# A change to a kernel

A Trainium2 kernel in raw Bass. Each change is traced through the code before it is run; then its result is given, and at the end why.

## The inputs

From the reference program:

~~~python
D_MODEL = 1024
BATCH = 1
SEQ = 512
DEPTH = 1
CHUNK = 64
N_META = 16
Q_BLOCK = 128
EPS = 1e-6
ROPE_THETA = 10000.0
CONV_W = 256
CONV_K = 3
MLA_HEADS = 8
QK_NOPE = 64
QK_ROPE = 32
QK_HEAD = QK_NOPE + QK_ROPE
V_HEAD = 64
MLA_W = MLA_HEADS * V_HEAD
Q_RANK = 256
KV_RANK = 128
RET_HEADS = 4
RET_HEAD = 64
RET_W = RET_HEADS * RET_HEAD
D_MIX = CONV_W + MLA_W + RET_W
IN_SPLITS = (CONV_W, CONV_W, CONV_W, CONV_W, Q_RANK, KV_RANK, QK_ROPE, MLA_W, RET_W, RET_W, RET_W, RET_W)
D_IN = int(np.sum(IN_SPLITS))
IN_OFFSETS = tuple(int(o) for o in np.cumsum(IN_SPLITS)[:-1])
MIX_WIDTH = D_MODEL
ATTN_WIDTH = MIX_WIDTH // 2
CONV_WIDTH = MIX_WIDTH - ATTN_WIDTH
HEAD_DIM = 64
N_HEADS = ATTN_WIDTH // HEAD_DIM
DILATED_PATTERNS = ((128, 1), (512, 4), (2048, 16))
CONV_KERNEL = 31
N_EXPERTS = 16
CAPACITY_FACTOR = 2
D_FF_EXPERT = 2816
NEG_INF = -1e30
IN_COLS = 3 * ATTN_WIDTH + 2 * CONV_WIDTH
_drawn_inputs = setup_inputs
def setup_inputs(seed=0):
    out = dict(first_inputs(seed))
    for name, value in second_inputs(seed + 1).items():
        if name != "x":
            out[name + "_2"] = value
    return out
def setup_inputs(seed=0):
    import zlib
    import numpy as np
    out = dict(_drawn_inputs(seed))
    spreads = {}
    factors = {'conv_b': 5.803,
     'q_a_norm': 8.0,
     'kv_a_norm': 6.714,
     'q_norm': 8.0,
     'k_norm': 8.0,
     'ret_norm': 3.117,
     'norm1_g_2': 4.703,
     'q_norm_g_2': 8.0,
     'k_norm_g_2': 8.0,
     'conv_dw_b_2': 5.858,
     'conv_ln_g_2': 13.539,
     'conv_ln_b_2': 8.0,
     'norm2_g_2': 4.129}
    for name, (base, spread) in spreads.items():
        noise = np.random.default_rng([zlib.crc32(name.encode()), seed]).standard_normal(out[name].shape)
        drawn = base * np.exp(spread * noise) if base else spread * noise
        out[name] = __import__('jax').numpy.asarray(drawn.astype(out[name].dtype))
    for name, factor in factors.items():
        out[name] = (out[name] * factor).astype(out[name].dtype)
    return out
~~~

## The kernel

This version passes the check below. Parts that the changes do not touch are left out, as marked.

~~~python
from contextlib import ExitStack
import numpy as np
import concourse.bass as bass
from concourse import mybir
F32 = mybir.dt.float32
U32 = mybir.dt.uint32
ALU = mybir.AluOpType
ACT = mybir.ActivationFunctionType
AX = mybir.AxisListType
P = 128
D = 1024
KD = D // P
S = 512
NT = S // P
META = 16
LT = S + META
# ... lines 17 to 19 left out
QH, NOPE, ROPE, VH, MH = 96, 64, 32, 64, 8
RH, RD = 4, 64
C_CX, C_CB, C_CC, C_CZ, C_Q, C_KR, C_RQ, C_RV = 0, 256, 512, 768, 1024, 1408, 1952, 2464
H2, HD = 8, 64
TAPS, PAD = 31, 15
SH, CG_W = 4, 32
# ... lines 26 to 41 left out
TOTAL = 53200 + (16384 - SCRATCH) // 4
# ... lines 43 to 58 left out
    at = 0
# ... lines 60 to 70 left out
    at = 0
# ... lines 72 to 85 left out
        self.arena, self.at, self.end = arena, at, end
# ... lines 87 to 91 left out
class Own:
    def __init__(self, eng, sem):
        self.eng, self.sem, self.n = eng, sem, 0
    def __call__(self, ins):
        ins.then_inc(self.sem, 1)
# ... lines 97 to 100 left out
def build(nc, x, meta, wd, w_uq, w_ukv, w_router, w1, w3, w2, prm, ident_d, tab_d, iota_d, mask_d, out):
    with ExitStack() as ctx:
        A = ctx.enter_context(nc.sbuf_tensor("arena", [P, TOTAL], F32))
        PS = ctx.enter_context(nc.psum_tensor("PS", [P, 8, 512], F32))
        PF = PS[:, :, :].rearrange("p b c -> p (b c)")
        def sem(name):
            return ctx.enter_context(nc.semaphore(name))
        X = A[:, XOFF:XOFF + NT * D].rearrange("p (t d) -> p t d", t=NT)
        sm = Carve(A, SMALL, TOTAL)
# ... lines 110 to 139 left out
        c1 = Carve(A, 0, WS)
        UT = c1(KD * LT).rearrange("p (k c) -> p k c", k=KD)
        YT = A[:, 0:KD * S].rearrange("p (k c) -> p k c", k=KD)
# ... lines 143 to 159 left out
        UPW = A[:, PRE_AT:PRE_AT + 2 * 768 + 1024]
# ... lines 161 to 167 left out
        KT = c1(MH * LT).rearrange("p (h c) -> p h c", h=MH)
# ... lines 169 to 172 left out
        SD = [A[:, QK0:QK0 + 1792], BUFA[:, 0:1792], A[:, c1.at - 2048:c1.at - 256], A[:, BUFA_AT + 1792:BUFA_AT + 3584]]
        SCZ = A[:, QK0 + 1792:QK0 + 2816]
        RSQ = [BUFA[:, 0:512], BUFA[:, 512:1024]]
        RVAR = [BUFA[:, 1024:1536], BUFA[:, 1536:2048]]
        RFAC = [A[:, QK0:QK0 + 512], A[:, QK0 + 512:QK0 + 1024]]
        RTMP = A[:, QK0 + 1024:QK0 + 1536]
        PB = [BUFA[:, LT * i:LT * (i + 1)] for i in range(4)] + [A[:, QK0 + LT * i:QK0 + LT * (i + 1)] for i in range(2)]
        PT = [a.rearrange("p (f c) -> p f c", f=2) for a in (A[:, QK0 + 2 * LT:QK0 + 2 * LT + 1024], SCR)]
        PM0 = QK0 + 2 * LT + 1024
        PM = [A[:, PM0 + P * i:PM0 + P * (i + 1)] for i in range(2)]
        PTM = A[:, PM0 + 256:PM0 + 384]
        VM = A[:, PM0 + 384:PM0 + 896]
        KRG = c1(160).rearrange("p (t c) -> p t c", t=5)
        REP = c1(P)
        c2 = Carve(A, KD * LT, YT2_AT)
        U2f = c2(2048)
        U2 = [U2f[:, 0:D], U2f[:, D:2 * D]]
        UT2 = c2(KD * S).rearrange("p (k c) -> p k c", k=KD)
        CU2 = c2(4 * CW).rearrange("p (b c) -> p b c", b=4)
        CA = c2(4 * S).rearrange("p (b c) -> p b c", b=4)
        SCB = [c2(512), c2(512)]
        LV, LY, LA = c2(512), c2(512), c2(512)
        XN, XT1, XT2, XSQ = c2(512), c2(512), c2(512), c2(512)
        V2 = c2(NT * 512)
        QT2, KT2 = (c2(4 * S).rearrange("p (j c) -> p j c", j=4) for _ in range(2))
        SM = [A[:, 512 * i:512 * (i + 1)] for i in range(6)]
# ... lines 199 to 204 stand in the diff
        RG += [c2(RW) for _ in range(2)]
        DWD = [PT2.rearrange("p f c -> p (f c)"), c2(1024), U2f[:, 0:1024], U2f[:, 1024:2048]]
        LSQ = U2f.rearrange("p (b c) -> p b c", b=4)
        RING = [A[:, i * 2 * FF:(i + 1) * 2 * FF] for i in range(PAIRS)]
        PRE_IN = [A[:, WS:WS + FF], A[:, PRE_AT:PRE_AT + FF]]
        W2R = A[:, W2_AT:W2_AT + 2 * RH2].rearrange("p (h j c) -> p h j c", h=2, j=FJ)
        H2N = A[:, WS + WSLOT:WS + WSLOT + NT * D].rearrange("p (t d) -> p t d", t=NT)
        ca = Carve(A, WS, WS + WSLOT)
        S1, HH = ca(FH), ca(FH)
        HHJ = HH.rearrange("p (c j) -> p j c", j=FJ)
        HT = ca(FJ * P).rearrange("p (j c) -> p j c", j=FJ)
        cb = Carve(A, TB, TOTAL)
        SEL = cb(NT * CAP).rearrange("p (t c) -> p t c", t=NT)
        cb_g = cb.at
        G = cb(S)
        XE = cb(KD * CAP).rearrange("p (k c) -> p k c", k=KD)
        JUNK = A[:, cb_g:cb_g + D]
        YE = cb(512)
        XT = cb(512)
        H2TF = cb(D)
        H2T = H2TF.rearrange("p (k c) -> p k c", k=KD)
        AB = cb(S).rearrange("p (t c) -> p t c", t=NT)
        TRI = cb(P)
        CNT = cb(4 * NT).rearrange("p (t c) -> p t c", t=NT)
# ... lines 229 to 234 left out
        WSL = [A[:, WS + i * WSLOT:WS + (i + 1) * WSLOT] for i in range(2)]
# ... lines 236 to 240 left out
        dwd_ready tap_done conv_psum f2_psum b_exp b_one b_sig cu_done z_psum z_sq z_ms z_rs z_free zr_ready zT_psum zT_evac v_evac s2_psum nm2_ready
        p2_done pt2_psum pt2_evA pv2_psum ps2_ready yt2_evac cv_done ln_sum mean_psum cen_done lsq_done
        var_psum lv_ready lrs_done ly_ready y2_done op2_psum xo2_done h2n_ready h2T_psum h2T_ready lg_psum
        lg_sub lg_exp aff_ready ab_ready abT_psum cnt_done rank_done gates_ready sel_ready aux_ready gx_psum idg_psum idg_ready xt_ready xT_psum xe_ready s1_done hh_done
        ring_used ht_psum ht_evD ht_evA ye_ready sc_psum sc_add sc_copy out_done act_own dve_own gp_own""".split()
        s = {n: sem(n) for n in names}
        x_in = [sem(f"x_in{i}") for i in range(5)]
        ws_in = [sem(f"ws_in{i}") for i in range(2)]
        rg_in = [sem(f"rg_in{b}") for b in range(4)]
        ring_in = [sem(f"ring_in{i}") for i in range(PAIRS)]
        tail_in = [sem(f"tail_in{i}") for i in range(2)]
        pre_in = [sem(f"pre_in{i}") for i in range(2)]
        half_in = x_in[0:4]
        def place(m, first):
            return m if first and m < PRE else m - 1
        def landed(i, v, first):
            return v * 16 if i % PAIRS == PAIRS - 1 or first and i < PAIRS else v * 16 + 16
        ws_level, level = [], [0, 0]
        for g, (_, parts) in enumerate(GROUPS):
            level[g % 2] += 16 * len(parts)
            ws_level.append(level[g % 2])
        released = {0: ("lat_psum", 3), 1: ("sil_psum", 2), 2: ("e_psum", 5), 3: ("sil_psum", 6), 4: ("f_psum", 4),
                    5: ("f_psum", 8), 6: ("op_psum", 7), 7: ("op_psum", 8), 8: ("f2_psum", 4), 9: ("f2_psum", 8),
                    10: ("z_psum", 4), 11: ("z_psum", 8), 12: ("z_psum", 12)}
        def group(g):
            n = sum(c for _, c in GROUPS[g][1])
            return WSL[g % 2][:, 0:KD * n].rearrange("p (k c) -> p k c", k=KD)
        def score_banks(i):
            t = TURNS[i // MH]
# ... lines 270 to 275 stand in the diff
        def toks(t):
            return (t * P, P) if t < NT else (S, META)
        def ucol(t):
            return META + t * P if t < NT else 0
        UTX = UT[:, :, META:LT]
        LAT0 = META + 256
        block = ctx.enter_context(nc.Block())
        @block.sync
        def _(sp):
            def load_group(g):
                if g >= 2:
                    name, v = released[g - 2]
                    sp.wait_ge(s[name], v)
                at = 0
                for c, n in GROUPS[g][1]:
                    sp.dma_start(group(g)[:, :, at:at + n],
                                 wd[GROUPS[g][0]].rearrange("(k p) c -> p k c", p=P)[:, :, c:c + n]).then_inc(ws_in[g % 2], 16)
                    at += n
            sp.dma_start(X[:, 0, :], x[0:P, :]).then_inc(x_in[0], 16)
            sp.dma_start(ident, ident_d).then_inc(s["cst_in"], 16)
            for t in range(1, NT):
                sp.dma_start(X[:, t, :], x[t * P:(t + 1) * P, :]).then_inc(x_in[t], 16)
                if t == 1:
                    sp.dma_start(prm_s[:, 0:PRM_FIRST], prm[:, 0:PRM_FIRST]).then_inc(s["prm_in"], 16)
                    load_group(0)
# ... lines 301 to 325 left out
            sp.wait_ge(s["yt2_evac"], 4)
# ... lines 327 to 374 left out
        def _(gp):
# ... lines 376 to 399 left out
            gp.tensor_tensor(SQ[:, 0:512], SQ[:, 0:512], SQ[:, 512:1024], ALU.add).then_inc(s["gp_ready"], 1)
# ... lines 401 to 407 left out
            own(gp.tensor_scalar(tq_a, tq_a, HD ** -0.5, None, ALU.mult))
            own(gp.tensor_scalar(tq_b, tq_b, HD ** -0.5, None, ALU.mult))
# ... lines 410 to 419 left out
            def add_blocks(src, ready):
                for j in range(1, 4):
                    gp.wait_ge(s[ready], j + 1)
                    i = gp.tensor_tensor(LA, src[:, 0, :] if j == 1 else LA, src[:, j, :], ALU.add)
# ... lines 424 to 431 left out
        def _(act):
# ... lines 433 to 455 left out
            def rv_out(t):
                _, n = toks(t)
                act.wait_ge(s["rv_psum"], t + 1)
                act.activation(KR[0:n, t, :], PS[0:n, t % 2, 0:32], ACT.Copy)
                act.activation(RV[0:n, t * 256:(t + 1) * 256], PS[0:n, t % 2, 32:288], ACT.Copy).then_inc(s["rv_evac"], 1)
# ... lines 461 to 470 left out
            act.activation(MV, PS[:, 2, 0:288], ACT.Copy).then_inc(s["part_copy"], 1)
            rv_out(3), rv_out(4)
            act.wait_ge(s["lat_rstd"], 1)
            def evac(t):
# ... lines 475 to 480 left out
                if t < NT:
                    q = PS[:, 3:5, 0:384]
                    act.activation(QTOK[t % 2].rearrange("p (b c) -> p b c", b=2), q, ACT.Copy, scale=rstd[:, t:t + 1])
# ... lines 484 to 486 left out
                act.activation(KTOK[t % 2][0:n, :].rearrange("p (h c) -> p h c", h=MH)[:, :, 0:NOPE], kv[:, :, 0:NOPE], ACT.Copy, scale=r)
                act.activation(QSQ[0:n, 768:1280].rearrange("p (h c) -> p h c", h=MH), kv[:, :, 0:NOPE], ACT.Square, scale=r)
                act.activation(V1[0:n, t * 512:(t + 1) * 512].rearrange("p (h c) -> p h c", h=MH), kv[:, :, NOPE:128], ACT.Copy,
# ... lines 490 to 497 left out
            def qT_out(t):
                act.wait_ge(s["qT_psum"], t + 1)
                for f in range(2):
                    i = act.activation(QT[0:QH, 4 * f:4 * f + 4, t * P:(t + 1) * P],
                                       PS[0:QH, f, :].rearrange("p (h c) -> p h c", h=4), ACT.Copy, scale=prm_c("qn")[0:QH, :])
                i.then_inc(s["qT_evac"], 1)
            def rrT_out(t):
# ... lines 505 to 507 left out
                if t < NT:
                    act.activation(RQT[:, :, c:c + n], ps[:, 0:2, :], ACT.Copy)
                act.activation(RKT[:, :, c:c + n], ps[:, 2:4, 0:n], ACT.Copy).then_inc(s["rrT_evac"], 1)
# ... lines 511 to 535 left out
            act.activation(MR, PS[:, 4, 0:256], ACT.Copy).then_inc(s["part_copy"], 1)
            sil_exp(4), sil_sig(4), rrT_out(3), sil_exp(5), rrT_out(4), sil_sig(5)
            def conv_copy(b):
                act.wait_ge(s["f_psum"], 5 + 2 * b)
                act.activation(CU1[:, b, :].rearrange("p (h c) -> p h c", h=2), PS[:, 2:4, 0:LH], ACT.Copy).then_inc(s["cc_evac"], 1)
# ... lines 541 to 560 left out
            def pt_out(n):
# ... lines 562 to 565 left out
                act.activation(PT[n % 2][:, :, 0:c], PS[:, 4:6, 0:c], ACT.Copy).then_inc(s["pt_evac"], 1)
# ... lines 567 to 588 left out
            def zT_out(i):
# ... lines 590 to 592 left out
                act.activation(dst[:, :, t * P:(t + 1) * P], PS[:, i % 2, :].rearrange("p (j c) -> p j c", j=4), ACT.Copy)\
                    .then_inc(s["zT_evac"], 1)
            for i in range(2 * NT):
# ... lines 596 to 600 left out
                rsqrt_seed(rs[i % 2][:, 0:8], ms[i % 2][:, 0:8], 1.0 / HD).then_inc(s["z_rs"], 1)
# ... lines 602 to 608 left out
                    act.wait_ge(s["lv_ready"], 1)
                    own(act.activation(LY, LV, ACT.Ln))
                    own.settle()
                    act.activation(LY, LY, ACT.Exp, scale=-0.5).then_inc(s["lrs_done"], 1)
            def ln_exp(j):
                act.wait_ge(s["ly_ready"], j + 1)
                if j >= 2:
                    act.wait_ge(s["y2_done"], j - 1)
                act.activation(SCB[j % 2], CA[:, j, :], ACT.Exp, scale=-1.0).then_inc(s["sil_exp"], 1)
            def ln_sig(j):
                act.wait_ge(s["sil_one"], 9 + j)
                own(act.activation(SCB[j % 2], SCB[j % 2], ACT.Ln))
                own.settle()
                act.activation(SCB[j % 2], SCB[j % 2], ACT.Exp, scale=-1.0).then_inc(s["sil_sig"], 1)
            def v_out(t):
                act.wait_ge(s["z_psum"], 2 * NT + 1 + t)
                act.activation(V2[:, t * 512:(t + 1) * 512], PS[:, 4 + t % 4, :], ACT.Copy).then_inc(s["v_evac"], 1)
            ln_exp(0), ln_exp(1), ln_sig(0), ln_sig(1)
            zT_out(2 * NT - 1)
            ln_exp(2), v_out(0), ln_exp(3), ln_sig(2), ln_sig(3)
            for t in range(1, NT - 1):
                v_out(t)
            def probs2(i):
                act.wait_ge(s["nm2_ready"], i + 1)
                act.activation(SM[i % 6], SM[i % 6], ACT.Exp, scale=-1.0, bias=nmax[:, i % 4:i % 4 + 1],
# ... lines 634 to 645 stand in the diff
                if n == 0:
# ... lines 647 to 653 stand in the diff
            def h2n_out(t):
                act.activation(H2N[:, t, :].rearrange("p (k q) -> p k q", k=KD), X[:, t, :].rearrange("p (q k) -> p k q", k=KD), ACT.Copy, scale=rstd[:, t:t + 1]).then_inc(s["h2n_ready"], 1)
            for t in range(NT):
                if t == NT - 1:
                    act.wait_ge(s["op2_psum"], 7)
                    h2n_out(0), h2n_out(1), h2n_out(2)
                act.wait_ge(s["xo2_done"], 2 * t + 2)
                own(act.activation(JUNK, X[:, t, :], ACT.Square, accum_out=stat[:, t:t + 1]))
                own.settle()
                rsqrt_seed(rstd[:, t:t + 1], stat[:, t:t + 1], 1.0 / D).then_inc(s["ustat"], 1)
                if t < NT - 1:
                    act.wait_ge(s["part_psum"], 3 + t)
                    act.activation(LGQ, PS[:, 7, P:2 * P], ACT.Copy).then_inc(s["part_copy"], 1)
                act.wait_ge(s["lg_sub"], t + 1)
                act.activation(AEX[:, t, :], PS[:, 7, t * E:(t + 1) * E], ACT.Exp, scale=rstd[:, t:t + 1], bias=NMX[:, t:t + 1],
                               accum_out=ESUM[:, t:t + 1]).then_inc(s["lg_exp"], 1)
            h2n_out(NT - 1)
            act.preload_act_table(ACT.Silu)
            def gather_copy(e, halves):
                w = 512 // halves
                for a in range(halves):
                    act.wait_ge(s["gx_psum"], 2 * e + (a + 1) * (3 - halves))
                    act.activation(XT[:, a * w:(a + 1) * w], PS[:, 7 - a, 0:w], ACT.Copy).then_inc(s["xt_ready"], 3 - halves)
            def expert(e, first, last_one):
                act.wait_ge(s["ring_used"], e * CHUNKS + KD)
# ... lines 679 to 684 left out
                act.activation(HT[:, 0:4, :], PF[:, 0:4 * P].rearrange("p (j c) -> p j c", j=4), ACT.Copy).then_inc(s["ht_evA"], 1)
                if last_one:
                    for n in LAST_ACT:
                        act.wait_ge(s["sc_psum"], e * (2 * NT) + n + 1)
                        act.activation(X[:, n // 2, n % 2 * 512:n % 2 * 512 + 512], PS[:, LAST_BANK[n], :], ACT.Copy).then_inc(s["sc_copy"], 1)
# ... lines 690 to 695 left out
        def _(dve):
            own = Own(dve, s["dve_own"])
            def refine(y, sums, inv_n, have_v=None, signal=None):
                n, w = y.shape
                v, a = var[0:n, 0:w], newt[0:n, 0:w]
                if have_v is None:
                    own(dve.tensor_scalar(v, sums, inv_n, EPS, ALU.mult, ALU.add))
# ... lines 703 to 706 left out
                i = dve.scalar_tensor_tensor(y, a, 1.5, y, ALU.add, ALU.mult)
# ... lines 708 to 751 left out
            own(dve.tensor_scalar(var[:, 0:4], PS[:, 7, 32:36], 1.0 / 256, EPS, ALU.mult, ALU.add))
            own(dve.tensor_scalar(var[:, 4:8], PS[:, 7, 36:40], 1.0 / 128, EPS, ALU.mult, ALU.add))
            own(dve.tensor_scalar(var[0:META, 8:9], PS[0:META, 7, 40:41], 1.0 / 128, EPS, ALU.mult, ALU.add))
# ... lines 755 to 759 left out
            own(dve.tensor_reduce(krs, KRQ, AX.X, ALU.add))
# ... lines 761 to 765 left out
            own(dve.tensor_tensor(KRG, KRQ, KRT, ALU.add))
            def reduce_heads(t):
# ... lines 768 to 772 left out
                own(dve.tensor_reduce(m[0:n, 8:16], QSQ[0:n, 768:1280].rearrange("p (h c) -> p h c", h=MH), AX.X, ALU.add))
                if t < NT:
                    own(dve.tensor_reduce(m[:, 0:8], QSQ[:, 0:768].rearrange("p (h c) -> p h c", h=MH), AX.X, ALU.add))
                own.settle()
                dve.tensor_scalar(m[0:n, 8:16], m[0:n, 8:16], krs[0:n, t:t + 1], None, ALU.add).then_inc(s["ms_ready"], 1)
            def apply_heads(t):
# ... lines 779 to 784 left out
                if t < NT:
# ... lines 786 to 798 left out
                    dve.tensor_tensor(q[:, :, 64:96], t1, t2, ALU.add).then_inc(s["q_ready"], 1)
# ... lines 800 to 810 left out
            def rotate(t):
# ... lines 812 to 827 left out
                dve.tensor_tensor(t1, t1, t2, ALU.add).then_inc(s["rr_ready"], 1)
            def silu_one(i, e):
                dve.wait_ge(s["sil_exp"], i + 1)
                dve.tensor_scalar(e, e, 1.0e18, 1.0, ALU.min, ALU.add).then_inc(s["sil_one"], 1)
# ... lines 832 to 846 left out
            def ret_decay(i):
                h, b = 2 * (i // 10) + i % 2, i // 2 % 5
                dve.wait_ge(s["rs_psum"], i + 1)
                if b < NT:
                    n = S - b * P
                    o = [0, 512, 896, 1152][b]
                    ins = dve.tensor_tensor(SD[h][:, o:o + n], PS[:, i % 2, 0:n], dec[:, h, 0:n], ALU.mult)
                else:
                    ins = dve.tensor_tensor(SD[h][0:META, 1280:1792], PS[0:META, i % 2, :], dec[0:META, h, META:LT], ALU.mult)
                ins.then_inc(s["ret_s"], 1)
# ... lines 857 to 867 left out
            def ret_var(j):
                dve.wait_ge(s["ro_ms"], j + 1)
                dve.tensor_scalar(RVAR[j], PS[:, j, :], EPS, None, ALU.add).then_inc(s["ro_v"], 1)
            def ret_norm(j):
# ... lines 872 to 877 left out
                own(dve.scalar_tensor_tensor(RFAC[j], RTMP, 1.5, RFAC[j], ALU.add, ALU.mult))
# ... lines 879 to 896 left out
            def conv_ops():
# ... lines 898 to 901 left out
                for j in range(3):
                    for b in range(2):
                        w = prm_c("cw", b * 3 + j)
                        if j == 0:
                            own(dve.tensor_scalar(acc[b], CU1[:, b, 0:S], w, prm_c("cb", b), ALU.mult, ALU.add))
                        else:
                            own.settle(conv_last[b])
                            own(dve.scalar_tensor_tensor(acc[b], CU1[:, b, j:j + S], w, acc[b], ALU.mult, ALU.add))
# ... lines 910 to 964 left out
            def residual(q):
                t, n = TURNS[q // 2], q % 2
                dve.wait_ge(s["op_psum"], q + 1)
                xs = X[:, t, n * 512:(n + 1) * 512]
                dve.tensor_tensor(xs, xs, PS[:, out_bank(q), :], ALU.add).then_inc(s["xo_done"], 1)
# ... lines 970 to 993 left out
            def taps(b, j0, j1):
                at = SH * NPE
                for j in range(j0, j1):
                    if j == 0:
                        dve.wait_ge(s["cu_done"], b + 1)
                        dve.wait_ge(s["gp_ready"], 4)
                        i = dve.tensor_scalar(CA[:, b, :], CU2[:, b, at:at + S], prm_c("dwt", VTAPS * b), prm_c("dwb", b), ALU.mult, ALU.add)
                    else:
                        own.settle()
                        i = dve.scalar_tensor_tensor(CA[:, b, :], CU2[:, b, at + j:at + j + S], prm_c("dwt", VTAPS * b + j), CA[:, b, :],
                                                     ALU.mult, ALU.add)
# ... lines 1005 to 1008 left out
            def glu_one(j):
                dve.wait_ge(s["b_exp"], j + 1)
                dve.tensor_scalar(SCB[j % 2], SCB[j % 2], 1.0e18, 1.0, ALU.min, ALU.add).then_inc(s["b_one"], 1)
# ... lines 1012 to 1024 left out
            def ln_affine(j):
# ... lines 1026 to 1029 left out
                dve.tensor_scalar(CA[:, j, :], CA[:, j, :], prm_c("lng", j), prm_c("lnb", j), ALU.mult, ALU.add).then_inc(s["ly_ready"], 1)
            def ln_one(j):
                dve.wait_ge(s["sil_exp"], 9 + j)
                dve.tensor_scalar(SCB[j % 2], SCB[j % 2], 1.0e18, 1.0, ALU.min, ALU.add).then_inc(s["sil_one"], 1)
            def ln_out(j):
                dve.wait_ge(s["sil_sig"], 9 + j)
                dve.wait_ge(s["ly_ready"], j + 1)
                dve.tensor_tensor(YT2[:, 4 + j, :], SCB[j % 2], CA[:, j, :], ALU.mult).then_inc(s["y2_done"], 1)
            for i in range(2 * NT):
# ... lines 1039 to 1043 left out
                dve.tensor_reduce(ms[i % 2][:, 0:8], XSQ.rearrange("p (h c) -> p h c", h=H2), AX.X, ALU.add).then_inc(s["z_ms"], 1)
                dve.wait_ge(s["z_rs"], i + 1)
                dve.wait_ge(s["z_ms"], i + 1)
                refine(rs[i % 2][:, 0:8], ms[i % 2][:, 0:8], 1.0 / HD)
                xn = XN.rearrange("p (h c) -> p h c", h=H2)
                t1 = XT1.rearrange("p (h c) -> p h c", h=H2)
                t2 = XT2.rearrange("p (h c) -> p h c", h=H2)
                dve.tensor_tensor(xn, PS[:, 4 + i % 4, :].rearrange("p (h c) -> p h c", h=H2), bc(rs[i % 2][:, 0:8], HD), ALU.mult)\
# ... lines 1052 to 1055 left out
                own(dve.tensor_tensor(t1, xn, rows(ta[:, t, :], H2), ALU.mult))
                own(dve.tensor_tensor(t2[:, :, 0:32], xn[:, :, 32:64], rows(tb[:, t, 0:32], H2), ALU.mult))
                own(dve.tensor_tensor(t2[:, :, 32:64], xn[:, :, 0:32], rows(tb[:, t, 32:64], H2), ALU.mult))
                own.settle()
                dve.tensor_tensor(t1, t1, t2, ALU.add).then_inc(s["zr_ready"], 1)
                if i < 3:
                    taps(3, [2, 8, 13][i], [8, 13, VTAPS][i])
                if i < 4:
                    dve.wait_ge(s["tap_done"], i + 1)
                    dve.wait_ge(s["conv_psum"], i + 1)
                    dve.tensor_tensor(CA[:, i, :], CA[:, i, :], PS[:, 2 + i % 2, :], ALU.add).then_inc(s["cv_done"], 1)
                if i == 4:
                    dve.wait_ge(s["mean_psum"], 1)
                    dve.wait_ge(s["cv_done"], 4)
                    for j in range(4):
                        dve.tensor_tensor(CA[:, j, :], CA[:, j, :], PS[:, 2, :], ALU.subtract).then_inc(s["cen_done"], 1)
                if i == 6:
                    dve.wait_ge(s["var_psum"], 1)
                    dve.tensor_scalar(LV, PS[:, 3, :], EPS, None, ALU.add).then_inc(s["lv_ready"], 1)
                if i == 7:
                    dve.wait_ge(s["lrs_done"], 1)
                    dve.wait_ge(s["lv_ready"], 1)
                    own(dve.tensor_tensor(LA, LY, LY, ALU.mult))
                    own.settle()
                    own(dve.scalar_tensor_tensor(LA, LA, -0.5, LV, ALU.mult, ALU.mult))
                    own.settle()
                    own(dve.scalar_tensor_tensor(LY, LA, 1.5, LY, ALU.add, ALU.mult))
                    own.settle()
                    ln_affine(0), ln_affine(1)
# ... lines 1085 to 1091 stand in the diff
                if i >= 4:
                    dve.wait_ge(s["p2_done"], i - 3)
                dve.tensor_tensor_reduce(out=SM[i % 6], in0=PS[:, 2 * (i // 2 % 2) + i % 2, :], in1=cm[:, S - P - t * P:2 * S - P - t * P], scale=-1.0,
                                         scalar=3.0e38, op0=ALU.add, op1=ALU.min, accum_out=nmax[:, i % 4:i % 4 + 1]).then_inc(s["nm2_ready"], 1)
            def norm_p2(n):
                li = linv[:, 2 * n:2 * n + 2]
                dve.wait_ge(s["p2_done"], 2 * n + 2)
                own(dve.reciprocal(li, lsum[:, 2 * n:2 * n + 2]))
                own.settle()
                for f in range(2):
                    p = SM[(2 * n + f) % 6]
                    ins = dve.tensor_scalar(p, p, li[:, f:f + 1], None, ALU.mult)
                ins.then_inc(s["ps2_ready"], 1)
            row_max2(0), row_max2(1)
            for n in range(NT * 4):
                norm_p2(n)
                if n + 1 < NT * 4:
                    row_max2(2 * n + 2), row_max2(2 * n + 3)
            def residual2(i):
# ... lines 1111 to 1117 stand in the diff
                    dve.wait_ge(s["lg_psum"], t)
                dve.tensor_tensor(H2T[:, 4 * f:4 * f + 4, :], PS[:, 4 + f, :].rearrange("p (k c) -> p k c", k=4),
                                  bc(prm_c("n2g", 4 * f, 4), P), ALU.mult).then_inc(s["h2T_ready"], 1)
            def row_rstd(t):
                dve.wait_ge(s["ustat"], 9 + t + 1)
                refine(rstd[:, t:t + 1], stat[:, t:t + 1], 1.0 / D)
            def logit_max(t):
                dve.wait_ge(s["lg_psum"], t + 1)
                own(dve.tensor_reduce(NMX[:, t:t + 1], PS[:, 7, t * E:(t + 1) * E], AX.X, ALU.max, negate=True))
                own.settle()
                dve.tensor_tensor(NMX[:, t:t + 1], NMX[:, t:t + 1], rstd[:, t:t + 1], ALU.mult).then_inc(s["lg_sub"], 1)
            def affinities(t):
                dve.wait_ge(s["lg_exp"], t + 1)
                own(dve.reciprocal(EINV[:, t:t + 1], ESUM[:, t:t + 1]))
                own.settle()
                dve.tensor_scalar(AB[:, t, :], AEX[:, t, 0:1].to_broadcast([P, P]), EINV[:, t:t + 1], None, ALU.mult).then_inc(s["ab_ready"], 1)
                dve.tensor_scalar(AFF[:, t, :], AEX[:, t, :], EINV[:, t:t + 1], None, ALU.mult).then_inc(s["aff_ready"], 1)
            def count(t, c, bank, c0, c1, op, value, into):
                return dve.tensor_scalar(into[:, 0:c1 - c0], PS[:, bank, c0:c1], value[:, t, :], None, op, ALU.add, accum_out=CNT[:, t, c:c + 1])
            def count_equal(t, bank, value, into):
                return dve.scalar_tensor_tensor(into[:, 0:P], PS[:, bank, t * P:(t + 1) * P], value[:, t, :], TRI, ALU.is_equal, ALU.mult,
                                                accum_out=CNT[:, t, 2:3])
            def count_early(t, bank, value, into):
                m = (NT - 1) * P
                if t >= 1:
# ... lines 1143 to 1145 left out
            def count_last_tile(e, bank, value):
# ... lines 1147 to 1153 left out
                dve.tensor_reduce(RANK, CNT, AX.X, ALU.add).then_inc(s["rank_done"], 1)
# ... lines 1155 to 1207 left out
            def expert(e, last_one):
# ... lines 1209 to 1224 left out
                for n in LAST_DVE if last_one else range(2 * NT):
                    t, d = n // 2, n % 2
                    dve.wait_ge(s["sc_psum"], e * (2 * NT) + n + 1)
                    xs = X[:, t, d * 512:(d + 1) * 512]
                    b = LAST_BANK[n] if last_one else [3, 4, 5, 7][n % 4]
                    dve.tensor_tensor(xs, xs, PS[:, b, :], ALU.add).then_inc(s["sc_add"], 1)
# ... lines 1231 to 1236 left out
        def _(pe):
# ... lines 1238 to 1279 left out
            def quarters(dst, lhs, rhs):
                for k in range(KD):
                    q = 32 * (k % 4)
                    i = pe.matmul(dst[q:q + 32], lhs(k), rhs(k), start=k < 4, stop=k >= 4, skip_group_check=True)
# ... lines 1284 to 1329 left out
            def ret_qk(t):
# ... lines 1331 to 1336 left out
                wg = group(2)
                project(PS[:, 2, :], lambda k: UT[:, k, c:c + n], lambda k: wg[:, k, :], "e_psum")
# ... lines 1339 to 1341 left out
            def gate_in(i):
# ... lines 1343 to 1350 left out
                wg, at = (w1g, 288 + i * P) if i < 2 else (group(3), (i - 2) * P)
                project(PS[:, SIL_BANK[i], :], lambda k: wg[:, k, at:at + P], lambda k: UTX[:, k, :], "sil_psum")
# ... lines 1353 to 1380 left out
            def ret_out(j):
                pe.wait_ge(s["ret_s"], 10 * j + 10)
                pe.wait_ge(s["sil_done"], 6 - j)
                for b in range(5):
                    for f in range(2):
                        h = 2 * j + f
                        if b < NT:
                            i = pe.matmul(PS[64 * f:64 * f + 64, 6 + j, b * P:S], RV[:, b * 256 + h * 64:b * 256 + h * 64 + 64],
                                          SD[h][:, [0, 512, 896, 1152][b]:][:, 0:S - b * P], start=b == 0, stop=False, skip_group_check=True)
                        else:
                            i = pe.matmul(PS[64 * f:64 * f + 64, 6 + j, :], RV[0:META, 1024 + h * 64:1088 + h * 64], SD[h][0:META, 1280:1792],
                                          start=False, stop=True, skip_group_check=True)
# ... lines 1393 to 1397 left out
            def scores(i):
# ... lines 1399 to 1404 left out
                ins = pe.matmul(PS[:, b, 0:m], q, KT[0:QH + NT, h, 0:m], start=True, stop=True)
                if n > m:
                    ins = pe.matmul(PS[:, b + 1, 0:n - m], q, KT[0:QH + NT, h, m:n], start=True, stop=True)
                ins.then_inc(s["s_psum"], 1)
            def conv_project(n, k):
                wg = group(4 + n // 4)
                blk = (n % 2) * 256 + ((n % 4) // 2) * P
                if n >= 4:
                    for h in range(2):
                        i = pe.matmul(PS[:, 2 + 2 * (n % 2) + h, 0:LH], wg[:, k, blk:blk + P], UT[:, k, META - 2 + h * LH:META - 2 + (h + 1) * LH],
                                      start=k == 0, stop=k == KD - 1)
                else:
                    i = pe.matmul(PS[:, n + 2, :], wg[:, k, blk:blk + P], UTX[:, k, :], start=k == 0, stop=k == KD - 1)
# ... lines 1418 to 1459 left out
            def values(n):
# ... lines 1461 to 1466 left out
                for b in range(t + 1):
                    for f in range(2):
                        h = 2 * j + f
                        i = pe.matmul(PS[64 * f:64 * f + 64, 6 + k % 2, j * P:(j + 1) * P], V1[:, b * 512 + h * VH:b * 512 + (h + 1) * VH],
                                      PT[n % 2][:, f, b * P:(b + 1) * P], start=j == 0 and b == 0, stop=False, skip_group_check=True)
                if j == 3:
                    pe.wait_ge(s["ptm_evac"], k + 2)
                    for m in range(4):
                        i = pe.matmul(PS[:, 6 + k % 2, m * P:(m + 1) * P], VM[:, m * P:(m + 1) * P], PTM, start=False, stop=True, skip_group_check=True)
# ... lines 1476 to 1481 left out
            def out_project(q, k0, k1):
                t, n = TURNS[q // 2], q % 2
                if q < 2 and k0 == 0:
                    pe.wait_ge(ws_in[(6 + n) % 2], ws_level[6 + n])
                if q in (2, 6) and k0 == 0:
                    pe.wait_ge(s["yo_free"], q // 2 + 1)
                if q >= 4 and k0 == 0:
                    pe.wait_ge(s["xo_done"], q - 3 if q < 6 else q - 1)
                wg = group(6 + n)
                for k in range(k0, k1):
                    i = pe.matmul(PS[:, out_bank(q), :], YT[:, k, t * P:(t + 1) * P] if k < 6 else SRZ[:, (k - 6) * 512 + t * P:(k - 6) * 512 + (t + 1) * P],
                                  wg[:, k, :], start=k == 0, stop=k == KD - 1)
# ... lines 1494 to 1534 left out
            def conv_in2(j, f, c0, c1):
# ... lines 1536 to 1538 left out
                wg = group(g)
                i = project(PS[:, (2 * j + f) % 4, c0:c1], lambda k: wg[:, k, blk:blk + P], lambda k: UT2[:, k, c0:c1])
# ... lines 1541 to 1549 left out
            pe.wait_ge(s["xo_done"], 2 * NT)
            for j in range(1, 4):
                if j >= 2:
                    pe.wait_ge(s["cu_done"], j - 1)
                conv_in2(j, 0, 0, S), conv_in2(j, 1, 0, S)
            def turn_z(i):
                pe.wait_ge(s["zr_ready"], i + 1)
                if i >= 2:
                    pe.wait_ge(s["zT_evac"], i - 1)
                else:
                    pe.wait_ge(s["cu_done"], 4)
                for j in range(4):
                    ins = pe.transpose(PS[:, i % 2, j * P:(j + 1) * P], XT1[:, j * P:(j + 1) * P], ident)
                ins.then_inc(s["zT_psum"], 1)
            def conv(b):
                pe.wait_ge(rg_in[b], 16 * 4 * SH)
                pe.wait_ge(s["dwd_ready"], b + 1)
                if b < 2:
                    pe.wait_ge(s["cu_done"], 4)
                else:
                    pe.wait_ge(s["cv_done"], b - 1)
                for q in range(NPE):
                    for i in range(4):
                        n = q * 4 + i
                        ins = pe.matmul(PS[CG_W * i:CG_W * (i + 1), 2 + b % 2, :], DWD[b][:, n * CG_W:(n + 1) * CG_W],
# ... lines 1575 to 1581 stand in the diff
                    pe.matmul(PS[:, 2 * (n % 2) + f, :], QT2[64 * f:64 * f + 64, j, t * P:(t + 1) * P], KT2[64 * f:64 * f + 64, j, :],
                              start=True, stop=True).then_inc(s["s2_psum"], 1)
            for i in range(3 * NT):
                g, t = 10 + i // NT, i % NT
                if t == 0:
                    pe.wait_ge(ws_in[g % 2], ws_level[g])
                if i >= 4:
                    pe.wait_ge(s["z_free"], i - 3)
                if i == 3 * NT - 1:
                    pe.wait_ge(s["zT_evac"], 2 * NT)
                    pe.wait_ge(s["lv_ready"], 1)
                    scores2(0), scores2(1)
                wg = group(g)
                project(PS[:, 4 + i % 4, :], lambda k: UT2[:, k, t * P:(t + 1) * P], lambda k: wg[:, k, :], "z_psum")
                if 1 <= i <= 2 * NT:
                    turn_z(i - 1)
                if i < 4:
                    conv(i)
                if i == 4:
                    pe.wait_ge(s["cv_done"], 4)
                    pe.wait_ge(s["ln_sum"], 1)
                    pe.matmul(PS[:, 2, :], LN_ONES, LA, start=True, stop=True).then_inc(s["mean_psum"], 1)
                if i == 6:
                    pe.wait_ge(s["ln_sum"], 2)
                    pe.matmul(PS[:, 3, :], LN_ONES, LA, start=True, stop=True).then_inc(s["var_psum"], 1)
            def turn_p2(n):
                pe.wait_ge(s["ps2_ready"], n + 1)
                if n >= 1:
                    pe.wait_ge(s["pt2_evA"], n)
                for f in range(2):
# ... lines 1612 to 1627 stand in the diff
                t, n = i // 2, i % 2
# ... lines 1629 to 1656 stand in the diff
                pe.wait_ge(s["xo2_done"], 2 * t + f + 1)
                if t >= 1:
                    pe.wait_ge(s["h2T_ready"], 2 * (t - 1) + f + 1)
                for k in range(4 * f, 4 * f + 4):
                    i = pe.transpose(PS[:, 4 + f, (k % 4) * P:(k % 4 + 1) * P], X[:, t, k * P:(k + 1) * P], ident)
                i.then_inc(s["h2T_psum"], 1)
            def logits(t, f):
                pe.wait_ge(s["h2T_ready"], 2 * t + f + 1)
                for k in range(4 * f, 4 * f + 4):
                    i = pe.matmul(PS[:, 7, t * E:(t + 1) * E], H2T[:, k, :], wr[:, k, 0:E], start=k == 0, stop=k == KD - 1, skip_group_check=True)
                if f == 1:
# ... lines 1668 to 1673 stand in the diff
                pe.matmul(PS[:, 7, t * E:(t + 1) * E], LGQ, stack, start=True, stop=True, skip_group_check=True).then_inc(s["lg_psum"], 1)
            def turn_own(t, bank):
                return pe.transpose(PS[:, bank, t * P:(t + 1) * P], AB[:, t, :], ident)
            def turn_aff(t):
                pe.wait_ge(s["ab_ready"], t + 1)
                turn_own(t, 6).then_inc(s["abT_psum"], 1)
            for t in range(NT):
                if t >= 1:
                    out_project2(2 * t, 0, 4)
                    router_turn(t - 1, 1)
                    out_project2(2 * t, 4, KD)
                else:
                    out_project2(0, 6, KD)
                if t >= 1:
                    logit_quarters(t - 1)
                    out_project2(2 * t + 1, 0, 2)
                    logits_of(t - 1)
                    out_project2(2 * t + 1, 2, 4)
                else:
                    out_project2(2 * t + 1, 0, 4)
                router_turn(t, 0)
                if t >= 1:
                    turn_aff(t - 1)
                out_project2(2 * t + 1, 4, KD)
# ... lines 1698 to 1707 left out
            def gather(e, halves):
                w = 512 // halves
                for a in range(halves):
                    for t in range(NT):
                        pe.wait_ge(s["sel_ready"], e * NT + t + 1)
                        for f in range(2):
                            i = pe.matmul(PS[64 * f:64 * f + 64, 7 - a, 0:w], SEL[:, t, :], H2N[:, t, f * 512 + a * w:f * 512 + (a + 1) * w],
                                          start=t == 0, stop=t == NT - 1, skip_group_check=True)
                    i.then_inc(s["gx_psum"], 3 - halves)
            def slots(e):
                pe.wait_ge(s["aux_ready"], e + 1)
                pe.wait_ge(s["xe_ready"], 2 * e + 2)
                for t in range(NT):
                    for f in range(2):
                        i = pe.matmul(PS[64 * f:64 * f + 64, 7, 0:2], SEL[:, t, :], AUXE[:, t, :],
                                      start=t == 0, stop=t == NT - 1, skip_group_check=True)
# ... lines 1724 to 1731 left out
            def up13(e, third, first, last_one):
                bank = 3 if third else 0
                for c in range(KD):
# ... lines 1735 to 1747 left out
                    for c0, w in FCH:
                        for f in range(2):
                            i = pe.matmul(PS[64 * f:64 * f + 64, bank + c0 // 512, 0:w], XE[:, k, :], slot[:, f * FH + c0:f * FH + c0 + w],
                                          start=n % KD == 0, stop=n % KD == KD - 1, skip_group_check=True)
                    i.then_inc(s["ring_used"], 1)
            def expert(e, first, last_one):
# ... lines 1754 to 1772 left out
                def preload(n):
                    pe.matmul(PS[:, LAST_BANK[n], :], ident, X[:, n // 2, n % 2 * 512:n % 2 * 512 + 512], start=True, stop=False, skip_group_check=True)
# ... lines 1775 to 1786 left out
                for f in range(2):
                    for j in range(FJ):
                        for d in range(2):
# ... lines 1790 to 1797 left out
                            ins = pe.matmul(PS[64 * d:64 * d + 64, 6, :], HT[:, j, 64 * f:64 * f + 64], W2R[:, f, j, d * 512:(d + 1) * 512],
                                            start=f == 0 and j == 0, stop=f == 1 and j == FJ - 1, skip_group_check=True)
                            if at in CHUNK_TO:
                                ins.then_inc(s["ring_used"], 1)
# ... lines 1802 to 1807 left out
                for n in range(2 * NT):
# ... lines 1809 to 1812 left out
                    pe.matmul(PS[:, b, :], G[64 * d:64 * d + 64, t * P:(t + 1) * P], YE[64 * d:64 * d + 64, :],
                              start=fresh, stop=True, skip_group_check=last_one).then_inc(s["sc_psum"], 1)
# ... lines 1815 to 1821 left out
def _tables():
# ... lines 1823 to 1835 left out
    for names, dim, pos in ((("mcc", "mss"), ROPE, pos1), (("rcc", "rss"), RD, pos1), (("bcc", "bss"), HD, pos2)):
# ... lines 1837 to 1860 left out
        at, n = PRM[name]
# ... lines 1862 to 1907 left out
~~~

## The check

Each version is built for the chip and then run in the instruction-level simulator with its race detector on. The run must end, and the outputs must be finite and agree with the reference within bounds. A version can fail by a data race, a semaphore race, a deadlock, NaN or inf, wrong values, a read of memory that it has not written, or a refusal by the build. The simulator fills memory that was never written with NaN and refuses most reads of bytes that still belong to an earlier tile.

## Change 1, to the kernel above

~~~diff
--- before.py
+++ after.py
@@ -199,6 +199,7 @@
         PT2 = c2(1024).rearrange("p (f c) -> p f c", f=2)
         tq_a, tq_b, tk_a, tk_b = (c2(4 * 64).rearrange("p (t c) -> p t c", t=4) for _ in range(4))
         YT2 = A[:, YT2_AT:WS].rearrange("p (k c) -> p k c", k=KD)
+        P2T = [a.rearrange("p (u f c) -> p u f c", u=2, f=2) for a in (U2f, A[:, c2.at - 2048:c2.at])]
         LN_ONES = c2(P)
         RG = [A[:, RW * g:RW * (g + 1)] for g in range(7)]
         RG += [A[:, YT2_AT + RW * g:YT2_AT + RW * (g + 1)] for g in range(7)]
@@ -270,6 +271,8 @@
             return [2 * (i % 2), 2 * (i % 2) + 1] if t == NT - 1 else [i % 2] if t == 0 else [i % 4]
         def score_free(i):
             return max([j + 1 for j in range(i) if set(score_banks(j)) & set(score_banks(i))], default=0)
+        def turn2(n):
+            return 2 * (n // 8) + n % 2, n // 2 % 4
         def out_bank(q):
             return q - 2 if q in (2, 3) else 2 + q % 2
         SIL_BANK = [2, 7, 7, 7, 7, 6]
@@ -634,12 +637,13 @@
                                accum_out=lsum[:, i:i + 1]).then_inc(s["p2_done"], 1)
             def pt2_out(n):
                 act.wait_ge(s["pt2_psum"], n + 1)
-                if n >= 1:
-                    act.wait_ge(s["pv2_psum"], n)
-                act.activation(PT2, PS[:, 4:6, :], ACT.Copy).then_inc(s["pt2_evA"], 1)
-            def yt2_out(t):
-                act.wait_ge(s["pv2_psum"], 4 * (t + 1))
-                act.activation(YT2[:, 0:4, t * P:(t + 1) * P], PS[:, 7 - t % 2, :].rearrange("p (j c) -> p j c", j=4), ACT.Copy)\
+                if n >= 4:
+                    act.wait_ge(s["pv2_psum"], n // 2 - 1)
+                act.activation(P2T[n // 2 % 2][:, n % 2], PS[:, 4:6, :], ACT.Copy).then_inc(s["pt2_evA"], 1)
+            def yt2_out(m):
+                act.wait_ge(s["pv2_psum"], 2 * m + 2)
+                c = m // 2 * 2 * P
+                act.activation(YT2[:, m % 2 * 2:m % 2 * 2 + 2, c:c + 2 * P], PS[:, 6 + m % 2, :].rearrange("p (j c) -> p j c", j=2), ACT.Copy)\
                     .then_inc(s["yt2_evac"], 1)
             for n in range(NT * 4):
                 probs2(2 * n), probs2(2 * n + 1)
@@ -647,7 +651,7 @@
                     v_out(NT - 1)
                 if n >= 1:
                     pt2_out(n - 1)
-                if n % 4 == 1 and n > 4:
+                if n % 4 == 2 and n > 4:
                     yt2_out(n // 4 - 1)
             pt2_out(NT * 4 - 1)
             yt2_out(NT - 1)
@@ -1085,7 +1089,7 @@
             ln_one(0), ln_affine(2), ln_one(1), ln_out(0), ln_affine(3), ln_out(1)
             ln_one(2), ln_one(3), ln_out(2), ln_out(3)
             def row_max2(i):
-                t = i // H2
+                t = turn2(i // 2)[0]
                 dve.wait_ge(s["s2_psum"], i + 1)
                 if i >= 6:
                     dve.wait_ge(s["pt2_psum"], i // 2 - 2)
@@ -1111,7 +1115,7 @@
                 t, n = i // 2, i % 2
                 dve.wait_ge(s["op2_psum"], i + 1)
                 xs = X[:, t, n * 512:(n + 1) * 512]
-                dve.tensor_tensor(xs, xs, PS[:, (i - 1) % 4 if i else 7, :], ALU.add).then_inc(s["xo2_done"], 1)
+                dve.tensor_tensor(xs, xs, PS[:, i % 4, :], ALU.add).then_inc(s["xo2_done"], 1)
             def rowT_out2(t, f):
                 dve.wait_ge(s["h2T_psum"], 2 * t + f + 1)
                 if t >= 1:
@@ -1575,7 +1579,7 @@
                                         RG[4 * b + i][:, SH * q:SH * q + S], start=q == 0, stop=q == NPE - 1, skip_group_check=True)
                 ins.then_inc(s["conv_psum"], 1)
             def scores2(n):
-                t, j = n // 4, n % 4
+                t, j = turn2(n)
                 if n >= 2:
                     pe.wait_ge(s["nm2_ready"], 2 * n - 2)
                 for f in range(2):
@@ -1612,16 +1616,16 @@
                     for b in range(NT):
                         ins = pe.transpose(PS[:, 4 + f, b * P:(b + 1) * P], SM[(2 * n + f) % 6][:, b * P:(b + 1) * P], ident)
                 ins.then_inc(s["pt2_psum"], 1)
-            def values2(n):
-                t, j = n // 4, n % 4
-                pe.wait_ge(s["pt2_evA"], n + 1)
-                if j == 0 and t >= 2:
-                    pe.wait_ge(s["yt2_evac"], t - 1)
+            def values2(q):
+                j = q % 4
+                pe.wait_ge(s["pt2_evA"], 2 * q + 2)
+                if j % 2 == 0 and q >= 4:
+                    pe.wait_ge(s["yt2_evac"], j // 2 + 1)
                 for b in range(NT):
                     for f in range(2):
                         h = 2 * j + f
-                        ins = pe.matmul(PS[64 * f:64 * f + 64, 7 - t % 2, j * P:(j + 1) * P], V2[:, b * 512 + h * HD:b * 512 + (h + 1) * HD],
-                                        PT2[:, f, b * P:(b + 1) * P], start=b == 0, stop=b == NT - 1, skip_group_check=True)
+                        ins = pe.matmul(PS[64 * f:64 * f + 64, 6 + j // 2, j % 2 * 256:j % 2 * 256 + 256], V2[:, b * 512 + h * HD:b * 512 + (h + 1) * HD],
+                                        P2T[q % 2][:, :, f, b * P:(b + 1) * P], start=b == 0, stop=b == NT - 1, skip_group_check=True)
                 ins.then_inc(s["pv2_psum"], 1)
             pe.wait_ge(s["v_evac"], NT - 1)
             def out_project2(i, k0, k1):
@@ -1629,28 +1633,30 @@
                 if t == 0 and k0 == 0:
                     pe.wait_ge(ws_in[(13 + n) % 2], ws_level[13 + n])
                 if k0 == 0:
-                    pe.wait_ge(s["yt2_evac"], t + 1 if i else NT - 1)
-                if i >= 5 and k0 == 0:
+                    pe.wait_ge(s["yt2_evac"], 2 * (t // 2) + 2)
+                if i == 0 and k0 == 0:
+                    pe.wait_ge(s["nm2_ready"], 2 * 4 * NT - 2)
+                if i >= 4 and k0 == 0:
                     pe.wait_ge(s["xo2_done"], i - 3)
                 wg = group(13 + n)
                 for k in range(k0, k1):
-                    ins = pe.matmul(PS[:, (i - 1) % 4 if i else 7, :], YT2[:, k, t * P:(t + 1) * P], wg[:, k, :], start=k == 0, stop=k == KD - 1)
+                    ins = pe.matmul(PS[:, i % 4, :], YT2[:, k, t * P:(t + 1) * P], wg[:, k, :], start=k == 0, stop=k == KD - 1)
                 if k1 == KD:
                     ins.then_inc(s["op2_psum"], 1)
             for n in range(NT * 4):
                 if n + 2 < NT * 4:
                     scores2(n + 2)
-                if n == 1:
+                if n == 2:
                     pe.wait_ge(s["v_evac"], NT)
-                if n >= 1:
-                    values2(n - 1)
+                if n >= 2 and n % 2 == 0:
+                    values2(n // 2 - 1)
                 turn_p2(n)
                 if n == NT * 4 - 2:
                     pe.wait_ge(s["y2_done"], 4)
                     out_project2(0, 0, 3)
                 if n == NT * 4 - 1:
                     out_project2(0, 3, 6)
-            values2(NT * 4 - 1)
+            values2(NT * 2 - 1)
             pe.wait_ge(s["tab_in"], 128)
             pe.wait_ge(s["nm2_ready"], 2 * 4 * NT)
             def router_turn(t, f):
@@ -1668,6 +1674,7 @@
                     i.then_inc(s["lg_psum"], 1)
             def logit_quarters(t):
                 pe.wait_ge(s["h2T_ready"], 2 * t + 2)
+                pe.wait_ge(s["yt2_evac"], NT)
                 quarters(PS[:, 7, P:2 * P], lambda k: wr[:, k, :], lambda k: H2T[:, k, :])
             def logits_of(t):
                 pe.wait_ge(s["part_copy"], 3 + t)
~~~

### Trace

1. Hunks in order.
- Layout: `P2T`, two views of 2048 columns, one over `U2f` and one over `A[:, c2.at - 2048:c2.at]`.
- `turn2(n)`: new map from turn to (t, j).
- - ACT `pt2_out`, `yt2_out`: write P2T and YT2; read banks 4:6 and 6 + m%2; waits on `pv2_psum`.
- ACT loop: `yt2_out` moves from n%4==1 to n%4==2.
- DVE `row_max2`: t from `turn2`. `residual2`: bank i%4.
- PE `scores2`, `values2` (8 calls of 256 columns, banks 6 and 7), `out_project2` (banks, waits), loop.
- `logit_quarters`: an added wait, `yt2_evac` NT.

2. Which bytes is the second view? Before that line come `PT2 = c2(1024)` and four `c2(4 * 64)...`, each 256 columns: 1024 + 1024 = 2048. So it is PT2 plus tq_a to tk_b exactly, and nothing is allocated anew. The generator of the tables is unpacked at once, so c2.at is past them. Each view rearranges to u=2, f=2, c=512.

3. Are those bytes still in use at the first writes? `U2f` holds DWD[2], DWD[3] and LSQ; PT2 holds DWD[0]; the tables feed the rotation of q and k.
- `pt2_out(0)` waits for `pt2_psum` 1, raised by PE after its conv matmuls; the Trainium skill's TensorE page says matmuls start and complete in program order, so the DWD reads are over.
- LSQ: PE waited at i == 6 on `ln_sum` 2, before turn_p2(0). The increment itself stands in lines left out, but the mean/variance chain makes it the end of the LSQ sum.
- Tables: the multiplications are under `own`, then `own.settle()`, then the add increments `zr_ready`; turn_z(7) waits for 8, on PE before any `pt2_psum`. Also closed.

4. Turn map: n=0 gives (0,0), n=1 (1,0), n=2 (0,1), n=7 (1,3), n=8 (2,0), n=15 (3,3). All 16 pairs appear once. `row_max2(i)` uses turn2(i//2)[0], so the mask matches. `nmax`, `lsum`, SM and score banks remain indexed by i or n on every side. scores2(1) needs tile 1 of QT2; `zT_evac` 2*NT was awaited before it.

5. Shapes. `P2T[n // 2 % 2][:, n % 2]` is [128,2,512], as is PS[:,4:6,:]. In values2 the moving operand `P2T[q % 2][:, :, f, b * P:(b + 1) * P]` is [128,2,128], step 1024 within the partition, 256 columns; the output is [64,256]. Same count, different rank. Does the builder object? On the chip a later dimension is an element step along the partition, so the access itself is legal, and 256 fp32 fit a bank. The builder's rank check is not visible; this stays a small risk of refusal.

6. Values. For q, u = n%2 is tile 2*(q//4)+u, and lands at columns j%2*256 + u*128 of bank 6 + j//2. `yt2_out(m)` takes q = 2m, 2m+1: m=0 bank 6, heads j 0,1, c=0; m=1 bank 7, j 2,3, c=0; m=2 bank 6, c=256; m=3 bank 7, c=256. The view (j=2, c=256) matches the YT2 slice [128,2,256]. Does `start=b == 0` of q=1 damage q=0 in the same bank? The Trainium skill's PSUM page says that start clears bits of the bank and quadrants, not data; q=0's accumulation has finished by then, and f=0 and f=1 occupy different quadrants.

7. P2T reuse. n=4 and 5 (slot 0) wait for `n // 2 - 1` = 1, values2(0); n=6 waits for 2; n=15 for 6, values2(5), the last reader of slot 1. Right each time. values2(q) waits for `pt2_evA` 2q+2, both halves.

8. Trips on PE and ACT. PE n=2: scores2(4), `v_evac` 4, values2(0) needing pt2_evA 2, which ACT gives at its n=1 and n=2 from turn_p2(0), (1). PE n=10: values2(4) needs `yt2_evac` 1; ACT raised it at n=6 after pv2 2, from PE n=4. PE n=14: values2(6) needs pt2_evA 14 and yt2_evac 2; ACT n=10 gives the latter after pv2 4, PE n=8. ACT n=14 waits for pv2 6, PE n=12. The tail: pt2_out(15) wants pv2 6; values2(7) wants pt2_evA 16; yt2_out(3) wants pv2 8. No cycle. Four yt2_out calls remain, so SP's `yt2_evac` 4 is met, and follows the last P2T read.

9. Banks 6 and 7 at the start: values2(0) writes bank 6, last read by v_out(2); values2(2) bank 7, last read by v_out(3). Both are covered by v_evac 4. Afterwards ACT reads 6 while PE writes 7, and the evac waits separate the turnover.

10. out_project2(0) at n=14 writes bank 0 rather than 7. Scores of n=14 were in banks 0, 1, read by row_max2(28), (29); the new wait `nm2_ready` 30 covers them. Can 30 arrive? scores2(14) was issued at PE n=12; row_max2(29) wants pt2_psum 12 and p2_done 26, both reachable. scores2(15) uses banks 2, 3. Its open group lies across values2 and the transposes, which use other banks. YT2 columns 0:128 need m=0,1: wait 2. i=4 to 7 wait for yt2_evac 4. Bank reuse: i=4 waits xo2_done 1 (i=0), i=7 waits 4 (i=3). i=1 to 3 follow nm2_ready 32. residual2 reads i%4, the same bank.

11. With bank 7 now read by yt2_out(3), who writes it next? `quarters(PS[:, 7, P:2 * P]...` behind yt2_evac NT. `turn_aff(0)` into bank 6 comes later on PE. router_turn(0,0) writes bank 4, whose last pt2_out was awaited through pt2_evA 16. ACT reaches yt2_out(3) without needing logits, so the added wait cannot lock.

12. Left open: SP lines 301 to 325 may load into U2f before yt2_evac 4; RING[0] and RING[1] overlap it. Those lines are left out, and no printed line shows such a load, so the verdict does not rest on one.

13. Weighing: no printed fault was found. The riskiest new access is the ACT write of P2T[0] over U2f, closed against LSQ and DWD by PE's `ln_sum` 2 wait and the order to `pt2_psum`. What remains is an unseen early load into U2f, or the matmul's rank mismatch. The forecast is that the version passes.

Verdict before the run: it passes the check (chance of passing: 80 in 100).

### Result

The version passed the check. It also gave the right result on a Trainium2 chip.

## Why change 1 passed

A near version failed with a data race:

~~~text
PsumBankConflict: PSUM bank conflict (core 0): PE WRITE(PS) and the earlier Activation READ(PS) both use PSUM bank 7, partitions 0-31, and nothing orders them: the earlier instruction is Activation instruction #296 and engine PE is only synchronized with Activation instructions through #295.
Prior Instruction I-1026 : ACT Activation wait:S[pv2_psum]>=8 out=[dt.float32@arena_set+30976:[[56784, 128], [512, 2], [1, 256]]] in=[dt.float32@PS_set+3584:[[4096, 128], [1, 512]], 0, 1, 0] func=ActivationFunctionType.Copy  update:S[yt2_evac]++1
[cut]
~~~

From that version to this one:

~~~diff
--- before.py
+++ after.py
@@ -1675,4 +1675,5 @@
             def logit_quarters(t):
                 pe.wait_ge(s["h2T_ready"], 2 * t + 2)
+                pe.wait_ge(s["yt2_evac"], NT)
                 quarters(PS[:, 7, P:2 * P], lambda k: wr[:, k, :], lambda k: H2T[:, k, :])
             def logits_of(t):
~~~

The easiest place to break was PSUM bank 7 after the last pair of turns. `yt2_out(m)` now reads `PS[:, 6 + m % 2, :]`, so the last call, m = 3, reads bank 7 after `pv2_psum` 2*3+2 = 8. The next PE write there is `quarters(PS[:, 7, P:2 * P], ...)` in `logit_quarters(0)`. Before it, `out_project2(0)` to `out_project2(2)` wait only for `yt2_evac` 2, and `h2T_ready` comes from DVE, with no printed wait that includes `yt2_out(3)`. The wait for 4 in `out_project2(4)` comes later on PE.

`pe.wait_ge(s["yt2_evac"], NT)` supplies the missing order. The near version differs by that line alone. Its message names the ACT read with `wait:S[pv2_psum]>=8`, PS offset 3584 = 7*512 and `update:S[yt2_evac]++1`: that is `yt2_out(3)`. PE knew ACT only through #295, likely `pt2_out(15)`, which `values2(7)` awaits by `pt2_evA` 16. The PE write is likely that of `logit_quarters(0)`.

In the kernel before the change, `7 - t % 2` put the last evacuation in bank 6, and bank 7's last read, t = 2, was covered by `NT - 1` before `out_project2(0)`. The rule is the PSUM page's and the message's: two engines on one bank and quadrant need an order.

The trace in hindsight. Step 11 decided it: it asked who writes bank 7 after `yt2_out(3)`, named `quarters`, and closed it by `yt2_evac` NT; the near version's race shows that this line is needed. Step 13 ranked the P2T[0] write over U2f as riskiest, while the shown failure was in bank 7.

The result settles step 5's doubt: the builder accepts the [128,2,128] moving operand against a [64,256] output. It also settles step 12's, as far as the run goes: no load from the left-out SP lines raced with P2T. That step's ring overlap rests on `FF`, whose definition is left out, and step 3's claim about the end of the LSQ sum rests partly on the left-out increment of `ln_sum`.

To carry over. When a change moves the last evacuation to another PSUM bank, find the next PE write to that bank and check that a wait that covers that evacuation (its own count, or that of a later ACT compute instruction, for example), not an earlier count or an earlier ACT instruction, stands before it.
